# A change to a kernel

A Trainium2 kernel in Tile. Each change is traced through the code before it is run; then its result is given, and at the end why.

## The inputs

From the reference program:

~~~python
D_MODEL = 1024
BATCH = 1
SEQ = 1024
DEPTH = 1
DEC_BATCH = 8
DEC_SEQ = 8
PAST_LEN = 8192
PAGE_SIZE = 128
GROUP_W = D_MODEL // 4
MIX_W = 4 * GROUP_W
RET_HEADS = 4
RET_DK = GROUP_W // RET_HEADS
RET_DV = GROUP_W // RET_HEADS
RET_CHUNK = 64
ROPE_BASE = 10000.0
HG_HEADS = 4
HG_DK = GROUP_W // HG_HEADS
HG_DV = GROUP_W // HG_HEADS
HG_CHUNK = 16
HG_MIN_FORGET = 1e-30
SSD_HEADS = 4
SSD_HEADDIM = GROUP_W // SSD_HEADS
SSD_GROUPS = 2
SSD_STATE = 128
SSD_CONV = 4
SSD_CHUNK = 128
SSD_CONV_DIM = GROUP_W + 2 * SSD_GROUPS * SSD_STATE
S5_CH = 16
S5_GROUPS = GROUP_W // S5_CH
S5_STATE = 64
D_FF = 4 * D_MODEL
IN_COLS = 8 * GROUP_W + GROUP_W + SSD_CONV_DIM + SSD_HEADS + GROUP_W
EPS = 1e-6
kernel_name = 'hybrid_retention_hgrn2_ssd_s5_step'
_first_inputs = setup_inputs
_narrow_inputs = setup_inputs
~~~

The reference program's inputs, by name, type and shape:

~~~text
x_prompt: float32 [1, 1024, 1024]
x_sample: float32 [8, 8, 1024]
state_ret: float32 [1, 8, 4, 64, 64]
state_hgrn: float32 [1, 8, 4, 64, 64]
state_ssd: float32 [1, 8, 4, 128, 64]
state_ssd_conv: float32 [1, 8, 3, 768]
state_s5_re: float32 [1, 8, 16, 64]
state_s5_im: float32 [1, 8, 16, 64]
norm_mix: float32 [1, 1024]
w_in: float32 [1, 1024, 3332]
w_out: float32 [1, 1024, 1024]
hg_lb_logits: float32 [1, 256]
ssd_conv_w: float32 [1, 4, 768]
ssd_conv_b: float32 [1, 768]
ssd_dt_bias: float32 [1, 4]
ssd_a_log: float32 [1, 4]
ssd_d: float32 [1, 4]
ssd_norm: float32 [1, 256]
s5_a_re: float32 [1, 16, 64]
s5_a_im: float32 [1, 16, 64]
s5_log_dt: float32 [1, 16]
s5_b_re: float32 [1, 16, 64, 16]
s5_b_im: float32 [1, 16, 64, 16]
s5_c_re: float32 [1, 16, 16, 64]
s5_c_im: float32 [1, 16, 16, 64]
s5_d: float32 [1, 256]
s5_glu_w: float32 [1, 256, 256]
s5_glu_b: float32 [1, 256]
norm_mlp: float32 [1, 1024]
w_up: float32 [1, 1024, 4096]
w_down: float32 [1, 4096, 1024]
norm_final: float32 [1024]
~~~

## The kernel

This version passes the check below. Parts that the changes do not touch are left out, as marked.

~~~python
import math
from contextlib import ExitStack
import numpy as np
import concourse.bass as bass
import concourse.tile as tile
from concourse import mybir
from concourse._compat import with_exitstack
F32 = mybir.dt.float32
F32R = mybir.dt.float32r
I32 = mybir.dt.int32
U8 = mybir.dt.uint8
AF = mybir.ActivationFunctionType
OP = mybir.AluOpType
AX = mybir.AxisListType
PSUM = bass.MemoryType.PSUM
DRAM = bass.MemoryType.DRAM
NT = 1088
NP = 1024
TILES = [(t * 128, 128) for t in range(8)] + [(1024, 64)]
CHUNKS = [(0, 384), (384, 384), (768, 320)]
HALF = 544
PARTS = [(0, 288), (288, 256)]
QS = [(544, 288), (0, 288), (832, 256), (288, 256)]
EPS = 1e-6
COL = {'rq': 0, 'rk': 256, 'rv': 512, 'rg': 768, 'hq': 1024, 'hf': 1280, 'hi': 1536, 'hgate': 1792,
       'sz': 2048, 'sxbc': 2304, 'sdt': 3072, 'su': 3076}
IN_COLS = 3332
LOG_GAMMA = [math.log(1.0 - 2.0 ** (-5.0 - h)) for h in range(4)]
SEQ = ('qqqiiiiiii', 'BBBBiiBvvvBBvBvvBvvvBkkkkAAkkskkkxCxsBxxxsxxxxAsAAxxAssxxxxsAxxsAxxAAA', 'ooCoooooCooCCoCCooooooCooCoooCoooCooooooopppppppppCppppppppppppppppppppppppp')
ORDER = ([8, 0, 1, 2, 3, 4, 5, 6, 7], [0, 1, 2, 3, 4, 5, 6, 7, 8])
RW = 'tile'
PE_, PX_, PW_ = 2000, 0, 2000
BA, BT, BP = 2, 2, 2
NW, NSO, NSG = 9, 6, 2
RINGS = {'it': 4, 'scT': 2, 'qk': 2, 'ps': 2, 'qpk': 2, 'kh': 2, 'kst': 2, 'p0': 1, 'qh': 2, 'os': 2, 'sq': 1, 'mixt': 1,
         'ox': 1, 'S': 2, 'xbc': 2, 'qz': 2, 'z': 2, 'e': 2, 'smk': 1, 'v1': 1, 'v2': 1, 'xd': 1, 'btk': 1, 'y': 2,
         'csq': 1, 'cmix': 1, 'cox': 1, 'ST': 2}
NPL = 3
GROUPS = (2, 3, 3, 3, 3, 2)
AHEAD = 400
ND1, ND2 = 16, 12
def constants():
    c = {}
    p = np.arange(128)
    ident = np.eye(128, dtype=np.float32)
    ctri = (p[:, None] <= p[None, :]).astype(np.float32)
    q = np.arange(64)
    same = (q[:, None] // 8) == (q[None, :] // 8)
    ctri_s = np.zeros((128, 64), np.float32)
    ctri_s[:64] = (same & (q[:, None] <= q[None, :])).astype(np.float32)
    bmask = np.zeros((128, 8), np.float32)
    bmask[:64] = (q[:, None] // 8) == np.arange(8)[None, :]
    frac = np.arange(32, dtype=np.float32) * np.float32(1.0 / 31.0)
    angle = np.float32(1.0) / (10000.0 ** frac.astype(np.float64)).astype(np.float32)
# ... lines 55 to 91 left out
def tile_hybrid_trunk(ctx: ExitStack, tc: tile.TileContext, I, O, C):
    nc = tc.nc
    V, S, G, T = nc.vector, nc.scalar, nc.gpsimd, nc.tensor
    def pool(name, bufs=1, **k):
        return ctx.enter_context(tc.tile_pool(name=name, bufs=bufs, **k))
# ... lines 97 to 101 left out
    ps = psx.enter_context(tc.tile_pool(name='ps', bufs=2, space=PSUM))
    inp = ctx.enter_context(ExitStack())
    wp = inp.enter_context(tc.tile_pool(name='wp', bufs=1))
    st = inp.enter_context(tc.tile_pool(name='st', bufs=2))
    def early(n):
        return tc.high_priority(offset=n) if n >= 0 else tc.high_priority()
    def act(out, in_, func=AF.Copy, **k):
        S.activation(out, in_, func, **k)
    def tt(out, a, b, op, eng=None):
        (eng or V).tensor_tensor(out, a, b, op=op)
    def mul(out, a, b, eng=None):
        tt(out, a, b, OP.mult, eng)
    def add(out, a, b, eng=None):
        tt(out, a, b, OP.add, eng)
    def sub(out, a, b, eng=None):
        tt(out, a, b, OP.subtract, eng)
    def stt(out, a, s, b, op0, op1):
        V.scalar_tensor_tensor(out, a, s, b, op0=op0, op1=op1)
    def ts(out, a, s1, s2=None, op0=OP.mult, op1=None, eng=None):
        if op1 is None:
            (eng or V).tensor_scalar(out, a, s1, None, op0=op0)
        else:
            (eng or V).tensor_scalar(out, a, s1, s2, op0=op0, op1=op1)
    def bc(ap, shape):
        return ap.to_broadcast(shape)
    def rsqrt(out, src, scale, eps, shape):
        p, n = shape
        a = sm_p.tile([128, 16], F32, tag='rsa', name='rsa')[:p, :n]
        y = sm_p.tile([128, 16], F32, tag='rsy', name='rsy')[:p, :n]
        w = sm_p.tile([128, 16], F32, tag='rsw', name='rsw')[:p, :n]
# ... lines 132 to 140 left out
    def ring(tag, shape, name=None):
        return work['p'].tile(list(shape), F32, tag=tag, name=name or tag, bufs=RINGS[tag])
    def ringc(tag, shape):
        return work['c'].tile(list(shape), F32, tag=tag, name=tag, bufs=RINGS[tag])
    def so(name, shape=(128, 512)):
        return st.tile(list(shape), F32, tag='so', name=name, bufs=NSO)
    def sg_(name, shape=(128, 512), dt=F32):
        return st.tile(list(shape), dt, tag='sg', name=name, bufs=NSG)
    ident = pers.tile([128, 128], F32, name='ident')
    nc.sync.dma_start(ident, C['ident'])
    gate = sm_p.tile([128, 1], F32, name='gate', bufs=1)
    G.memset(gate, 0.0)
    act(gate, gate, AF.Sigmoid)
    gmix = pers.tile([128, 8], F32, name='gmix')
    small = pers.tile([128, 287], F32, name='small')
# ... lines 156 to 161 left out
    lev = pers.tile([128, 6, 64], U8, name='lev')
    ss = pers.tile([128, 16], F32, name='ss')
    rstd = pers.tile([128, 16], F32, name='rstd')
    nrstd = pers.tile([128, 16], F32, name='nrstd')
    R1 = pers.tile([128, NT], F32, name='R1')
    gmlp = pers.tile([128, 8], F32, name='gmlp')
    one = pers.tile([128, 1], F32, name='one')
    HH = pers.tile([128, 8, NT], F32R, tag='HH', name='HH', bufs=1)
    HL = pers.tile([128, 8, NT], F32R, tag='HL', name='HL', bufs=1)
    xp = I['x_prompt'].rearrange('o t d -> (o t) d')
    xs = I['x_sample'].rearrange('b t d -> (b t) d')
    XT = {}
    def fetch_x(t):
        m = 2 if 0 < t < 7 else 1
        xt = work['p'].tile([128, 2, 1024], F32, tag='u8', name='xt', bufs=2)
        if t < 8:
            nc.sync.dma_start(xt[:, :m], xp[t * 128:(t + m) * 128].rearrange('(a p) d -> p a d', p=128))
        else:
            nc.sync.dma_start(xt[:64, 0], xs)
        for j in range(m):
            XT[t + j] = xt[:, j]
    def load_x(t):
        t0, n = TILES[t]
        xt = XT[t]
        for hf in range(2):
            pt = ps.tile([128, 4, 128], F32, tag=('tr', 'pm')[hf], name='pt', bufs=2)
# ... lines 188 to 192 left out
        s2 = sm_p.tile([128, 2], F32, tag='s2', name='s2')
# ... lines 194 to 199 left out
    def row_rstd():
        for a in range(0, 9, 4):
            pt = ps.tile([128, 4, 128], F32, tag='tr', name='pt', bufs=BT)
            m = min(4, 9 - a)
            for t in range(a, a + m):
                n = TILES[t][1]
                T.transpose(pt[:, t - a, :n], bc(rstd[:n, t:t + 1], [n, 128]), ident[:n, :n])
            w = sum(TILES[t][1] for t in range(a, a + m))
            act(R1[:, a * 128:a * 128 + w], pt.rearrange('p a b -> p (a b)')[:, :w])
    w_in = I['w_in'].rearrange('o k c -> (o k) c')
    def load_w(*cols):
# ... lines 211 to 213 left out
        for k in range(0, 8, per):
            raw = wp.tile([128, 520], F32, tag='raw', name='raw', bufs=3)
            hi = wp.tile([128, 520], F32R, tag='whi', name='whi', bufs=NW)
            lo = wp.tile([128, 520], F32R, tag='wlo', name='wlo', bufs=NW)
# ... lines 218 to 229 left out
    def proj_tok(w, t, n):
        t0, m = TILES[t]
        acc = ps.tile([128, 512], F32, tag='acc', name='acc', bufs=BA)
        for k in range(8):
            hi, lo = w[k]
            T.matmul(acc[:m, :n], HH[:, k, t0:t0 + m], hi[:, :n], start=k == 0, stop=False)
            T.matmul(acc[:m, :n], HH[:, k, t0:t0 + m], lo[:, :n], start=False, stop=False)
            T.matmul(acc[:m, :n], HL[:, k, t0:t0 + m], hi[:, :n], start=False, stop=k == 7)
        return acc
    def proj_feat(w, c0, ci):
        a, n = CHUNKS[ci]
        acc = ps.tile([128, 512], F32, tag='acc', name='acc', bufs=BA)
        for k in range(8):
            hi, lo = w[k]
            T.matmul(acc[:, :n], hi[:, c0:c0 + 128], HH[:, k, a:a + n], start=k == 0, stop=False)
            T.matmul(acc[:, :n], hi[:, c0:c0 + 128], HL[:, k, a:a + n], start=False, stop=False)
            T.matmul(acc[:, :n], lo[:, c0:c0 + 128], HH[:, k, a:a + n], start=False, stop=k == 7)
        return acc
    mix_d = dram.tile([8, 128, NT], F32, name='mix_d')
    x_d = dram.tile([8, 128, NT], F32, name='x_d')
    def to_mix(g, t, y, tag):
        t0, n = TILES[t]
        pt = ps.tile([128, 4, 128], F32, tag='tr', name='pt', bufs=BT)
        for j in range(2):
            T.transpose(pt[:, j, :n], y[:n, j * 128:(j + 1) * 128], ident[:n, :n])
        m = ring(tag, (128, 2, 128))
        act(m[:, :, :n], pt[:, :2, :n])
        nc.sync.dma_start(mix_d[2 * g:2 * g + 2, :, t0:t0 + n].rearrange('a p n -> p a n'), m[:, :, :n])
    def h4(ap):
        return ap.rearrange('p (h d) -> p h d', h=4)
    def per_head(ap, n):
        return bc(ap[:, :, None], [n, 4, 64])
    SCR = {}
    def scratch(key, i, shape):
        SCR[key, i] = dram.tile(list(shape), F32, name=f'{key}{i}_d')
        return SCR[key, i]
    def in_gated(key, w, t):
        t0, n = TILES[t]
        acc = proj_tok(w, t, 512)
        with early(PE_):
            v, sg = so('vg'), sg_('sg')
            act(v[:n, :256], acc[:n, :256], scale=rstd[:n, t:t + 1])
            act(sg[:n, :256], acc[:n, 256:], AF.Sigmoid, scale=rstd[:n, t:t + 1])
            stt(v[:n, 256:], acc[:n, 256:], rstd[:n, t:t + 1], sg[:n, :256], OP.mult, OP.mult)
            nc.sync.dma_start(scratch(key, t, (128, 512))[:n], v[:n])
    def in_z(w, t):
        t0, n = TILES[t]
        acc = proj_tok(w, t, 260)
        with early(PE_):
            z, sg = so('z'), sg_('sg')
            act(sg[:n, :256], acc[:n, :256], AF.Sigmoid, scale=rstd[:n, t:t + 1])
            stt(z[:n, :256], acc[:n, :256], rstd[:n, t:t + 1], sg[:n, :256], OP.mult, OP.mult)
            ts(dt[:n, 4 * t:4 * t + 4], acc[:n, 256:260], rstd[:n, t:t + 1])
            nc.sync.dma_start(scratch('z', t, (128, 256))[:n], z[:n, :256])
# ... lines 284 to 319 left out
    def row_bc(ap, n):
        return bass.AP(tensor=ap.tensor, offset=ap.offset, ap=[[0, 128], [1, n]])
    def h4(ap):
        return ap.rearrange('p (h d) -> p h d', h=4)
    def per_head(ap, n):
        return bc(ap[:, :, None], [n, 4, 64])
    def sample_pairs(po, state, qz, kt, vt, fin, out):
        px = ps.tile([128, 2, 512], F32, tag='sc', name='px', bufs=1)
        for p in range(2):
            s0, sn = so('s0', (128, 8, 64)), so('sn', (128, 8, 64))
            for par in range(2):
                nc.sync.dma_start(s0[64 * par:64 * par + 64], state[0, :, 2 * p + par].rearrange('b k v -> k b v'))
            for b in range(8):
                T.matmul(px[:64, 0, p * 128 + b * 16:p * 128 + b * 16 + 16], s0[:, b], qz[:, 2 * p:2 * p + 2, b * 8:b * 8 + 8],
                         start=True, stop=True, skip_group_check=True)
            for par in range(2):
                h, r = 2 * p + par, slice(64 * par, 64 * par + 64)
                vx = sg_('vx', (64, 8, 64))
                mul(vx, bc(vt[:64, None, h * 64:h * 64 + 64], [64, 8, 64]), bc(bmask[:64, :, None], [64, 8, 64]), eng=G)
                pu = ps.tile([128, 4, 128], F32, tag='tr', name='pt', bufs=BT).rearrange('p a b -> p (a b)')
                T.matmul(pu, kt[:64, p * 128:p * 128 + 128], vx.rearrange('p b d -> p (b d)'), start=True, stop=True)
                fin(h, r, sn[r], s0[r], pu[r].rearrange('p (b d) -> p b d', b=8))
                nc.sync.dma_start(out[0, :, h].rearrange('b k v -> k b v'), sn[r])
        ox = ring('ox', (64, 4, 64))
        for p in range(2):
            act(ox[:, 2 * p:2 * p + 2].rearrange('p c (b t) -> p c b t', t=8),
                px[:64, 0, p * 128:p * 128 + 128].rearrange('p (b c t) -> p c b t', c=2, t=8))
        for h in range(4):
            T.matmul(po[:64, h * 64:h * 64 + 64], ox[:, h], ident[:64, :64], start=h == 0, stop=False, skip_group_check=True)
    def pipe(tile_, order):
        run = []
        for t in order:
            for g in run:
                next(g, None)
            g = tile_(t)
            next(g)
            run = (run + [g])[-3:]
            yield
        for _ in range(2):
            for g in run:
                next(g, None)
            yield
    def late_mix(t, y):
        t0, n = TILES[t]
        pt = ps.tile([128, 4, 128], F32, tag='tr', name='pt', bufs=BT)
        for j in range(2):
            T.transpose(pt[:, j, :n], y[:n, j * 128:(j + 1) * 128], ident[:n, :n])
        MH2, ML2 = work['late']
        act(MH2[:, :, t0:t0 + n], pt[:, :2, :n])
        sub(ML2[:, :, t0:t0 + n], pt[:, :2, :n], MH2[:, :, t0:t0 + n].bitcast(F32))
    def group_A():
        SBD = [ring('S', (128, 2, 128)) for i in range(2)]
        for s in SBD:
            G.memset(s, 0.0)
        def tile_(t):
            t0, n = TILES[t]
            vt = ring('it', (128, 512))
            nc.sync.dma_start(vt[:n], SCR['vg', t][:n])
            qk = ring('qk', (128, 512))
            nc.sync.dma_start(qk[:n], SCR['qk', t][:n])
            pt = ps.tile([128, 4, 128], F32, tag='tr', name='pt', bufs=BT)
            for j in range(4):
                T.transpose(pt[:, j, :n], qk[:n, j * 128:(j + 1) * 128], ident[:n, :n])
            qT = ring('ps', (128, 4, 128))
            act(qT[:, :, :n], pt[:, :, :n])
            sc = ps.tile([128, 2, 512], F32, tag='sc', name='a_sc', bufs=1)
# ... lines 386 to 394 left out
            po = ps.tile([128, 512], F32, tag='pm', name='a_po', bufs=BP)
            if t < 8:
                U = po[:, 256:].rearrange('p (a b) -> p a b', a=2)
# ... lines 398 to 401 left out
                def fin(h, r, sn, s0, pu):
                    add(sn, pu, s0)
                    act(sn, sn, scale=gam[r, h // 2:h // 2 + 1])
# ... lines 405 to 434 left out
            mu = sm_p.tile([128, 4], F32, tag='mu', name='mu')
# ... lines 436 to 441 left out
            vs = sm_p.tile([128, 4], F32, tag='vs', name='vs')
            V.tensor_reduce(vs[:n], h4(sq[:n]), axis=AX.X, op=OP.add)
            yield
            rr = sm_p.tile([128, 4], F32, tag='rr', name='rr')
# ... lines 446 to 449 left out
            yield
        yield from pipe(tile_, ORDER[0])
    def group_B():
        SBD = [ring('S', (128, 2, 128)) for i in range(2)]
        SCT = [ring('scT', (128, 4, 128)) for i in range(2)]
        SCS = work['p'].tile([64, 4, 64], F32, name='b_scs', bufs=1)
        KH = [ring('kh', (128, 2, 128)) for _ in range(2)]
        QZ = [ring('qz', (128, 512)) for _ in range(2)]
# ... lines 458 to 462 left out
        def tile_(t):
# ... lines 464 to 474 left out
            def halves(ap, hh):
                v = ap.rearrange('p b (m two h) -> p b m two h', two=2, h=hh)
                return v[:, :, :, 0, :], v[:, :, :, 1, :]
# ... lines 478 to 487 left out
            for hh in levels:
# ... lines 489 to 509 left out
                if slot % 4 == 0:
                    sc = ps.tile([128, 2, 512], F32, tag='sc', name='b_scp', bufs=1)
# ... lines 512 to 532 left out
            pt = ps.tile([128, 4, 128], F32, tag='tr', name='pt', bufs=BT)
# ... lines 534 to 538 left out
            d0 = sm_p.tile([128, 4], F32, tag='d0', name='d0')
            act(d0[:n], pt[:n, 2, :4])
            yield
            po = ps.tile([128, 512], F32, tag='pm', name='b_po', bufs=BP)
            if t < 8:
                U = po[:, 256:].rearrange('p (a b) -> p a b', a=2)
# ... lines 545 to 548 left out
                def fin(h, r, sn, s0, pu):
                    tot = pre.rearrange('p a (b t) -> p a b t', t=8)[r, h // 2, :, 7:8]
                    mul(sn, s0, bc(tot, [64, 8, 64]), eng=G)
                    add(sn, sn, pu)
# ... lines 553 to 579 left out
            vs = sm_p.tile([128, 4], F32, tag='vs', name='vs')
            V.tensor_reduce(vs[:n], h4(sq[:n]), axis=AX.X, op=OP.add)
            yield
            rr = sm_p.tile([128, 4], F32, tag='rr', name='rr')
# ... lines 584 to 587 left out
            yield
        yield from pipe(tile_, ORDER[0])
    def in_xbc():
        cw = st.tile([128, 6, 4], F32, name='c_cw', bufs=1)
        for j in range(4):
            nc.sync.dma_start(cw[:, :, j], I['ssd_conv_w'][0, j].rearrange('(b p) -> p b', p=128))
        cb = st.tile([128, 6], F32, name='c_cb', bufs=1)
        nc.sync.dma_start(cb, I['ssd_conv_b'][0].rearrange('(b p) -> p b', p=128))
        halo = st.tile([128, 6, 24], F32, name='c_halo', bufs=1)
        cs = I['state_ssd_conv'][0].rearrange('b j c -> (b j) c')
        for q in range(2):
            cst = so('c_cst', (32, 384))
            nc.sync.dma_start(cst[:24], cs[:, 384 * q:384 * q + 384])
            pt = ps.tile([128, 4, 128], F32, tag='tr', name='pt', bufs=BT)
# ... lines 602 to 604 left out
        last = st.tile([128, 6, 27], F32, name='c_last', bufs=1)
        prev = st.tile([128, 6, 3], F32, name='c_prev', bufs=1)
# ... lines 607 to 640 left out
        for q in range(2):
            lt = so('c_lt', (32, 384))
            pt = ps.tile([128, 4, 128], F32, tag='tr', name='pt', bufs=BT)
# ... lines 644 to 649 left out
    def group_C():
        dtb, alog, dsk = (work['c'].tile([128, 4], F32, name='c_' + x, bufs=1) for x in ('dtb', 'alog', 'dsk'))
# ... lines 652 to 654 left out
        nw = work['c'].tile([128, 256], F32, name='c_nw', bufs=1)
        nc.sync.dma_start(nw, row_bc(I['ssd_norm'], 256))
        ones = work['c'].tile([128, 128], F32, name='c_ones', bufs=1)
        G.memset(ones, 1.0)
        nexp = work['c'].tile([128, 4], F32, name='c_nexp', bufs=1)
        act(nexp, alog, AF.Exp)
        ts(nexp, nexp, -1.0)
        def sm(name, n=36):
            return work['c'].tile([128, n], F32, name='c_' + name, bufs=1)
        def v9(ap):
            return ap.rearrange('p (t h) -> p t h', h=4)
# ... lines 666 to 683 left out
        pb = ps.tile([128, 4, 128], F32, tag='tr', name='pt', bufs=BT).rearrange('p a b -> p (a b)')
# ... lines 685 to 700 left out
        pt = ps.tile([128, 4, 128], F32, tag='tr', name='pt', bufs=BT)
# ... lines 702 to 704 left out
        bs_d = dram.tile([36, 128], F32, name='bs_d')
        nc.sync.dma_start(bs_d, bsr[:36])
        ST = [ringc('ST', (128, 256)) for i in range(2)]
        yield
        def tile_(t):
# ... lines 710 to 717 left out
            sc = ps.tile([128, 512], F32, tag='tr', name='c_sc', bufs=2)[:, None]
# ... lines 719 to 729 left out
            pt = ps.tile([128, 4, 128], F32, tag='tr', name='pt', bufs=BT)
# ... lines 731 to 733 left out
            v1, v2, xd, btk = (ringc(x, (128, 256)) for x in ('v1', 'v2', 'xd', 'btk'))
            xps = h4(pt[:n, :2, :].rearrange('p a b -> p (a b)'))
            mul(h4(v1[:n]), xps, per_head(delta[:n, 4 * t:4 * t + 4], n))
            mul(h4(xd[:n]), xps, per_head(dsk[:n], n))
            act(btk[:n], pt[:n, 2:4, :].rearrange('p a b -> p (a b)'))
            mul(h4(v2[:n]), h4(v1[:n]), per_head(wl[:n, 4 * t:4 * t + 4], n), eng=G)
            yield
            po = ps.tile([128, 512], F32, tag='pm', name='c_po', bufs=BP)
            for h in range(4):
                T.matmul(po[:n, h * 64:h * 64 + 64], e[:n, h, :n], v1[:n, h * 64:h * 64 + 64],
                         start=h == 0, stop=True, skip_group_check=True)
            if t == 8:
                def cs(shape):
                    return work['stage'].tile(list(shape), F32, tag='cs', name='cs', bufs=4)
                px = ps.tile([128, 512], F32, tag='tr', name='px', bufs=2)[:, None]
                for p in range(2):
                    s0 = [cs((128, 4, 128)) for _ in range(2)]
                    for bh in range(2):
                        for par in range(2):
                            nc.sync.dma_start(s0[bh][:, :, 64 * par:64 * par + 64],
                                              I['state_ssd'][0, 4 * bh:4 * bh + 4, 2 * p + par].rearrange('b k v -> k b v'))
                        for b in range(4):
                            o = p * 64 + bh * 32 + b * 8
                            T.matmul(px[:, 0, o:o + 8], s0[bh][:, b], ct[:, p, bh * 32 + b * 8:bh * 32 + b * 8 + 8],
                                     start=True, stop=True, skip_group_check=True)
                    for par in range(2):
                        h = 2 * p + par
                        vx, sn = cs((64, 8, 64)), cs((128, 8, 64))
                        mul(vx, bc(v2[:64, None, h * 64:h * 64 + 64], [64, 8, 64]), bc(bmask[:64, :, None], [64, 8, 64]), eng=G)
                        pu = ps.tile([128, 4, 128], F32, tag='tr', name='pt', bufs=BT).rearrange('p a b -> p (a b)')
                        T.matmul(pu, btk[:64, p * 128:p * 128 + 128], vx.rearrange('p b d -> p (b d)'), start=True, stop=True)
                        ev = etots.rearrange('p (b h) -> p b h', h=4)[:, :, h:h + 1]
                        for bh in range(2):
                            mul(sn[:, 4 * bh:4 * bh + 4], s0[bh][:, :, 64 * par:64 * par + 64],
                                bc(ev[:, 4 * bh:4 * bh + 4], [128, 4, 64]), eng=G)
                        add(sn, sn, pu.rearrange('p (b d) -> p b d', b=8))
                        nc.sync.dma_start(O['s_ssd'][0, :, h].rearrange('b k v -> k b v'), sn)
                ox = ringc('cox', (128, 2, 64))
                act(ox, px[:, 0, :128].rearrange('p (a b) -> p a b', a=2))
                for p in range(2):
                    T.matmul(po[:64, 256 + p * 128:384 + p * 128], ox[:, p], ident, start=False, stop=False,
                             skip_group_check=True)
            y = ringc('y', (128, 256))
            if t > 0:
                if t < 8:
                    for g in range(2):
                        T.matmul(po[:n, 256 + g * 128:384 + g * 128], ct[:, g], ST[t % 2][:, g * 128:g * 128 + 128],
                                 start=False, stop=True, skip_group_check=True)
                mul(h4(y[:n]), h4(po[:n, 256:]), per_head(eb[:n, 4 * t:4 * t + 4], n))
                add(y[:n], y[:n], xd[:n], eng=G)
                add(y[:n], y[:n], po[:n, :256])
            else:
                add(y[:n], xd[:n], po[:n, :256])
            if t < 8:
                U = ps.tile([128, 512], F32, tag='pm', name='c_U', bufs=BP)[:, :256].rearrange('p (a b) -> p a b', a=2)
                for g in range(2):
                    T.matmul(U[:, g, :], btk[:n, g * 128:g * 128 + 128], v2[:n, g * 128:g * 128 + 128],
                             start=g == 0, stop=True, skip_group_check=True)
                sn = ST[(t + 1) % 2]
                Uf = U.rearrange('p a b -> p (a b)')
                if t == 0:
                    act(sn, Uf)
                else:
                    mul(h4(sn), h4(ST[t % 2]), per_head(etot[:, 4 * t:4 * t + 4], 128), eng=G)
                    add(sn, sn, Uf)
                if t == 7:
                    nc.sync.dma_start(O['p_ssd'][0, 0].rearrange('h k v -> k h v'), h4(sn))
            mul(y[:n], y[:n], zt[:n], eng=G)
            sq = ringc('csq', (128, 256))
            act(sq[:n], y[:n], AF.Square)
            vs = sm_p.tile([128, 4], F32, tag='vs', name='vs')
            V.tensor_reduce(vs[:n, :2], sq[:n].rearrange('p (g d) -> p g d', g=2), axis=AX.X, op=OP.add)
            yield
            rr = sm_p.tile([128, 4], F32, tag='rr', name='rr')
            rsqrt(rr[:n, :2], vs[:n, :2], 1.0 / 128, EPS, (n, 2))
            for g in range(2):
                c = slice(g * 128, g * 128 + 128)
                stt(y[:n, c], y[:n, c], rr[:n, g:g + 1], nw[:n, c], OP.mult, OP.mult)
            late_mix(t, y)
            yield
        yield from pipe(tile_, ORDER[1])
    low = pers.tile([128, 2], F32, name='b_low')
    oml = pers.tile([128, 2], F32, name='b_oml')
    def group_D(wu):
        def d2(name, shape=(128, 4, 132)):
            m = int(np.prod(shape[1:]))
            tag, nb = ('d2', ND2) if m > 256 else ('d1', ND1)
            return work['p'].tile(list(shape), F32, tag=tag, name=name, bufs=nb)
        cell = work['p'].tile([128, 64, 16], F32, name='d_cell', bufs=1)
        used = [0]
        def nt(m=1):
            a = cell[:, used[0]:used[0] + m, :]
            used[0] += m
            return a[:, 0] if m == 1 else a.rearrange('p a b -> p (a b)')
        lam = {}
        nat = d2('d_nat', (16, 4, 128))
        for i, nm in enumerate(('s5_a_re', 's5_a_im')):
            for c in range(2):
                nc.sync.dma_start(nat[:16, i, 64 * c:64 * c + 64], I[nm][0])
        ldt = nt()
        nc.sync.dma_start(ldt, row_bc(I['s5_log_dt'], 16))
        pt = ps.tile([128, 4, 128], F32, tag='tr', name='pt', bufs=BT)
        lre, lim = nt(), nt()
        for i in range(2):
            T.transpose(pt[:, i, :16], nat[:16, i, :], ident[:16, :16])
        act(lre, pt[:, 0, :16])
        act(lim, pt[:, 1, :16])
        def rnd(out, x, scale):
            ts(out, x, scale, 12582912.0, OP.mult, OP.add)
            ts(out, out, 12582912.0, op0=OP.subtract)
        wide = [nt(3) for _ in range(4)]
        def exp_(out, x, c):
            n, r, p_, w = (a[:, :c] for a in wide)
            ts(x, x, -87.0, 88.0, OP.max, OP.min)
            rnd(n, x, 1.4426950408889634)
            stt(r, n, -0.693359375, x, OP.mult, OP.add)
            stt(r, n, 2.12194440e-4, r, OP.mult, OP.add)
            ts(p_, r, 1.0 / 5040)
            for c in (1.0 / 720, 1.0 / 120, 1.0 / 24, 1.0 / 6, 0.5, 1.0):
                stt(p_, p_, c, r, OP.add, OP.mult)
            ts(w.bitcast(I32), n, 127.0, op0=OP.add)
            ts(w.bitcast(I32), w.bitcast(I32), 23, op0=OP.logical_shift_left)
            stt(out, p_, 1.0, w, OP.add, OP.mult)
# ... lines 857 to 908 left out
        pw = work['p'].tile([128, 2, 8, 16], F32, name='d_pw', bufs=1)
        wa = work['p'].tile([128, 4, 16], F32, name='d_wa', bufs=1)
# ... lines 911 to 922 left out
        E = []
# ... lines 924 to 960 left out
        def gb(ap):
            return bc(ap[:, :, None], [128, 16, 16])
# ... lines 963 to 969 left out
        for i in range(2):
# ... lines 971 to 974 left out
            pt = ps.tile([128, 4, 128], F32, tag='tr', name='pt', bufs=BT)
# ... lines 976 to 986 left out
        for i in range(2):
# ... lines 988 to 991 left out
            pt = ps.tile([128, 4, 128], F32, tag='tr', name='pt', bufs=BT)
# ... lines 993 to 997 left out
        u_d = dram.tile([16, 16, 8, 136], F32, name='u_d')
        for m in range(2):
            uf = work['p'].tile([128, 8, 136], F32, tag='u8', name='d_u', bufs=2)
# ... lines 1001 to 1008 left out
        UT = []
# ... lines 1010 to 1014 left out
        yg = work['p'].tile([128, 8, 16, 16], F32, tag='u8', name='d_yg', bufs=2)
        ygs = work['p'].tile([8, 8, 16, 16], F32, tag='u8', name='d_ygs', bufs=2)
# ... lines 1017 to 1024 left out
        def double(c, s, w, m, e):
            ecb, esb = (bc(x[:, :, None], [128, 16, m]) for x in e)
            lo, hi = slice(0, m), slice(m, 2 * m)
            mul(c[:, :, hi], c[:, :, lo], ecb)
            mul(w[:, :, lo], s[:, :, lo], esb)
            sub(c[:, :, hi], c[:, :, hi], w[:, :, lo])
            mul(s[:, :, hi], s[:, :, lo], ecb)
            mul(w[:, :, lo], c[:, :, lo], esb)
            add(s[:, :, hi], s[:, :, hi], w[:, :, lo])
# ... lines 1034 to 1037 left out
        pwr = work['p'].tile([128, 2, 8, 16], F32, name='d_pwr', bufs=1)
# ... lines 1039 to 1042 left out
        def outer(out, a, b, eng=None):
            mul(out, bc(a[:, :, None, :], [128, 4, 8, 16]), bc(b.rearrange('p t g -> p g t')[:, :, :, None], [128, 4, 8, 16]),
                eng=eng)
        def gelu(src, n, dst):
            y2, sg = d2('d_y2', (128, 512)), d2('d_sg', (128, 512))
            act(y2[:n], src[:n], AF.Square)
            ts(y2[:n], y2[:n], 0.044715, 1.0, OP.mult, OP.add)
            mul(y2[:n], y2[:n], src[:n])
            act(sg[:n], y2[:n], AF.Sigmoid, scale=2.0 * math.sqrt(2.0 / math.pi))
            mul(dst, src[:n].rearrange('p (g t c) -> p g t c', g=4, t=8), sg[:n].rearrange('p (g t c) -> p g t c', g=4, t=8))
        ygr = work['p'].tile([128, 512], F32, name='d_ygr', bufs=1)
        G.memset(ygr, 0.0)
        for q in range(4):
# ... lines 1056 to 1060 left out
            pf = ps.tile([128, 4, 128], F32, tag='tr', name='pt', bufs=BT)
            pk = ps.tile([128, 512], F32, tag='pm', name='d_pk', bufs=BP)
# ... lines 1063 to 1066 left out
            fb = work['p'].tile([128, 4, 192], F32, tag='d3', name='d_fb', bufs=2)
# ... lines 1068 to 1071 left out
            MM = d2('d_M', (128, 8, 4, 16))
# ... lines 1073 to 1088 left out
            pw_ = ps.tile([128, 2, 512], F32, tag='sc', name='d_pw_', bufs=1)
# ... lines 1090 to 1112 left out
            py = ps.tile([128, 512], F32, tag='pm', name='d_py', bufs=BP)
            pys = ps.tile([128, 512], F32, tag='pm', name='d_pys', bufs=BP)
# ... lines 1115 to 1123 left out
            pws = ps.tile([128, 4, 128], F32, tag='tr', name='pt', bufs=BT)
# ... lines 1125 to 1135 left out
        pt = ps.tile([128, 4, 128], F32, tag='tr', name='pt', bufs=BT)
# ... lines 1137 to 1150 left out
        pt = ps.tile([128, 4, 128], F32, tag='tr', name='pt', bufs=BT)
# ... lines 1152 to 1161 left out
        YT = {(k, nh): d2('d_yT', (128, 8, 64)) for k in range(2) for nh in range(2)}
# ... lines 1163 to 1165 left out
        for t in range(0, 8, 2):
            pt = ps.tile([128, 4, 128], F32, tag='tr', name='pt', bufs=BT)
# ... lines 1168 to 1173 left out
        pt = ps.tile([128, 4, 128], F32, tag='tr', name='pt', bufs=BT)
# ... lines 1175 to 1178 left out
        for nh in range(3):
            n = 512 if nh < 2 else 64
            for o in range(2):
                pg = ps.tile([128, 512], F32, tag='pm', name='d_pg', bufs=BP)
# ... lines 1183 to 1193 left out
    dt = pers.tile([128, 36], F32, name='c_dt')
    G.memset(dt, 0.0)
    def spill_x():
        for k in range(8):
            for a, n in CHUNKS:
                x = so('xf')
                add(x[:, :n], HH[:, k, a:a + n].bitcast(F32), HL[:, k, a:a + n].bitcast(F32), eng=G)
                nc.sync.dma_start(x_d[k, :, a:a + n], x[:, :n])
            yield
    def each(f, n, *cols):
        w = load_w(*cols)
        for i in (range(n) if n < 9 else ORDER[0]):
            f(w, i)
            yield
# ... lines 1208 to 1212 left out
    def run(seq):
        for k in seq:
            next(gens[k], None)
    with tc.tile_pool(name='wD', bufs=2, side='right', reuse_waits=RW) as p:
# ... lines 1217 to 1231 left out
        group_D(wu)
        run(SEQ[0])
    mixers = ctx.enter_context(ExitStack())
    work['p'] = mixers.enter_context(tc.tile_pool(name='wC', bufs=2, side='right', reuse_waits=RW))
    work['c'] = work['p']
    with tc.tile_pool(name='wA', bufs=2, side='right', reuse_waits=RW) as p:
        work['p'] = p
        run(SEQ[1])
    inp.close()
    work['p'] = work['c']
    def load_mix(k, p, hi, lo):
        mf = p.tile([128, NT], F32, tag='mf', name='mf', bufs=2)
        nc.sync.dma_start(mf, mix_d[k])
        for a, n in CHUNKS:
            act(hi[:, a:a + n], mf[:, a:a + n])
            sub(lo[:, a:a + n], mf[:, a:a + n], hi[:, a:a + n].bitcast(F32))
    def load_out(d, ks, p, bufs=2):
        n = len(ks)
        raw = p.tile([128, n, 128], F32, tag='oraw', name='oraw')
# ... lines 1251 to 1258 left out
        whi = p.tile([128, n, 128], F32R, tag='ohi', name='ohi', bufs=bufs)
        wlo = p.tile([128, n, 128], F32R, tag='olo', name='olo', bufs=bufs)
# ... lines 1261 to 1263 left out
    def out_mm(acc, w, parts):
        for i, (hi, lo) in enumerate(parts):
            T.matmul(acc, w[0][:, i], hi, start=i == 0, stop=False)
            T.matmul(acc, w[0][:, i], lo, start=False, stop=False)
            T.matmul(acc, w[1][:, i], hi, start=False, stop=i == len(parts) - 1)
    LATE, EARLY = (4, 5), (6, 7, 2, 3, 0, 1)
    HF = pers.tile([128, 8, NT], F32, tag='HH', name='HF', bufs=1)
    late = mixers.enter_context(tc.tile_pool(name='late', bufs=2, side='right', reuse_waits=RW))
    work['stage'] = late
    work['late'] = HL[:, 6:8], late.tile([128, 2, NT], F32R, name='ML2', bufs=1)
    def out_early():
        with tc.tile_pool(name='o1', bufs=2, reuse_waits=RW) as o1:
            ML = o1.tile([128, 6, NT], F32R, name='ML', bufs=1)
# ... lines 1277 to 1279 left out
            for d in range(8):
                w = load_out(d, EARLY, o1)
                xk = o1.tile([128, NT], F32, tag='mf', name='xk', bufs=2)
                nc.sync.dma_start(xk, x_d[d])
                for a, n in CHUNKS:
                    acc = ps.tile([128, 512], F32, tag='acc', name='acc', bufs=BA)[:, :n]
# ... lines 1286 to 1288 left out
    x1_d = dram.tile([8, 128, NT], F32, name='x1_d')
    t4_d = dram.tile([4, 128, HALF], F32, name='t4_d')
    h_d = dram.tile([16, 128, 7, HALF], F32, name='h_d')
    w_up, w_down = I['w_up'][0], I['w_down'][0]
    def out_late():
# ... lines 1294 to 1315 left out
        for u in range(32):
            qi, d = u // 8, u % 8
            a, n = QS[qi]
            acc = ps.tile([128, 512], F32, tag=('acc', 'pm')[u % 2], name='acc', bufs=BA)[:, :n]
# ... lines 1320 to 1329 left out
    def squares(qi):
        a, n = QS[qi]
        s = pair()
        for d in range(0, 8, 2):
            sq = pair() if d else s
            act(sq[:, :, :n], HF[:, d:d + 2, a:a + n], AF.Square)
            if d:
                add(s[:, :, :n], s[:, :, :n], sq[:, :, :n], eng=G)
        return s
    def factors(*parts):
# ... lines 1340 to 1342 left out
        rc = sm_p.tile([128, 6], F32, tag='rf', name='rf')[:, :k]
# ... lines 1344 to 1359 left out
        for c, (qi, _) in enumerate(parts):
# ... lines 1361 to 1364 left out
        for c, (qi, _) in enumerate(parts):
# ... lines 1366 to 1369 left out
    gens['p'] = out_late()
    cut = SEQ[2].rindex('o') + 1
    run(SEQ[2][:cut])
    xh = ctx.enter_context(tc.tile_pool(name='xh', bufs=1))
    XH = xh.tile([128, 2, 8, HALF], F32R, name='XH')
    XHF = XH.rearrange('p h k n -> p (h k n)')
    XLF = HL.rearrange('p k n -> p (k n)')
    XL = XLF.rearrange('p (h k n) -> p h k n', h=2, k=8)
    up = ctx.enter_context(ExitStack())
    up0 = up.enter_context(tc.tile_pool(name='up0', bufs=1, reuse_waits=RW))
    def pair():
        return up0.tile([128, 2, 288], F32, tag='cp', name='cp', bufs=5)
    def cp():
        return pair().rearrange('p a n -> p (a n)')[:, :HALF]
    def split(w, src, eng=None):
        act(w[:, 0], src)
        sub(w[:, 1], src, w[:, 0].bitcast(F32), eng=eng)
        return w
    def raw_up(j):
        out = []
        for h in range(2):
            raw = up0.tile([128, 4, 256], F32, tag='uraw', name='uraw', bufs=2)
            nc.scalar.dma_start(raw, w_up[h * 512:h * 512 + 512, j * 256:j * 256 + 256].rearrange('(a p) c -> p a c', p=128))
            out.append(raw)
        return out
    count = [0]
    def wring():
        count[0] += 1
        p, tag = (up0, 'w') if (count[0] - 1) % 8 < 4 else (upr, 'w2')
        return p.tile([128, 2, 4, 128], F32R, tag=tag, name='wu', bufs=4)
    def wform(src):
        return split(wring(), src)
    def plain_up(j):
        raw = raw_up(j)
        return [[wform(raw[h][:, :, i * 128:i * 128 + 128]) for h in range(2)] for i in range(2)]
    pair()
    WP = [plain_up(0)]
    run(SEQ[2][cut:])
    mixers.close()
    psx.close()
    upr = up.enter_context(tc.tile_pool(name='upr', bufs=1, reuse_waits=RW))
# ... lines 1411 to 1413 left out
    def bank(tag=None):
        banks[0] ^= 1
        return ps2.tile([128, 1024], F32, tag='acc%d' % (banks[0] if tag is None else tag), name='acc', bufs=2)
    def both(acc):
        return acc[:, 512 - PARTS[0][1]:512 + PARTS[1][1]]
    ORD = (0, 1, 2, 3, 4, 6, 5)
    BANK = (0, 1, 0, 2, 0, 0, 2)
    FIRST = (True, True, False, True, False, False, False)
    def mms(acc, W, X, first):
        for i, (w, x) in enumerate(zip(W, X)):
            T.matmul(acc, w[0], x[0], start=first and i == 0, stop=False, skip_group_check=True)
            T.matmul(acc, w[0], x[1], start=False, stop=False, skip_group_check=True)
            T.matmul(acc, w[1], x[0], start=False, stop=i == len(W) - 1, skip_group_check=True)
    def wparts(W):
        return [(W[:, 0, k], W[:, 1, k]) for k in range(W.shape[2])]
    def htile():
        return upr.tile([128, 2, 576], F32, tag='h', name='h', bufs=4)
# ... lines 1431 to 1444 left out
    T3 = ctx.enter_context(tc.tile_pool(name='t3', bufs=1, side='right', reuse_waits=RW)).tile([128, 2, 4, HALF], F32R, name='T3')
    sums = {}
    def raw_x(c, kk):
        o, n = PARTS[c]
        xq = upr.tile([128, 5, 288], F32, tag='xq', name='xq', bufs=2)
        for h in range(2):
            nc.sync.dma_start(xq[:, 1 + 2 * h:3 + 2 * h, :n],
                              x1_d[kk + 4 * h].rearrange('p (s n) -> p s n', s=2)[:, :, o:o + n])
        return xq
    first_x = [raw_x(0, 0)]
    ng = upr.tile([128, 8], F32, name='ng')
    ts(ng, gmlp, -1.0)
    def sums_x(c):
        o, n = PARTS[c]
        for kk in range(4):
# ... lines 1460 to 1468 left out
            if not sums:
                sums[0] = pers.tile([128, 2, 4, 2, HALF], F32R, tag='HH', name='T12', bufs=1)
# ... lines 1471 to 1474 left out
    def t4_x(c):
        o, n = PARTS[c]
        t4 = upr.tile([128, 5, 288], F32, tag='xq', name='xq', bufs=2)[:, :4, :n]
        nc.sync.dma_start(t4, t4_d[:, :, o:o + n].rearrange('k p n -> p k n'))
        for kk in range(0, 4, 2):
            h, l = XH[:, 1, kk:kk + 2, o:o + n], XL[:, 1, kk:kk + 2, o:o + n]
            act(h, t4[:, kk:kk + 2])
            sub(l, t4[:, kk:kk + 2], h.bitcast(F32))
    for _ in gens['p']:
        pass
    hs = {}
    def plain(a, n, j):
        half, c = a // HALF, int(n == 256)
        o = PARTS[c][0]
        acc = bank()
        for i in range(2):
            for h in range(2):
                mms(acc[:, 512 - n + i * n:512 + i * n], wparts(WP[j][i][h]),
                    [(XH[:, half, k, o:o + n], XL[:, half, k, o:o + n]) for k in range(4 * h, 4 * h + 4)], h == 0)
        return acc[:, 512 - n:512 + n]
# ... lines 1495 to 1558 left out
    def xform(f, o, n):
        if f in (2, 3):
            return [tuple(sums[0][:, q, kk, 3 - f, o:o + n] for q in range(2)) for kk in range(4)]
        if f == 4:
            return [tuple(T3[:, i, kk, o:o + n] for i in range(2)) for kk in range(4)]
        half, k0 = {0: (0, 0), 1: (0, 4), 5: (1, 0), 6: (1, 4)}[f]
        return [(XH[:, half, k, o:o + n], XL[:, half, k, o:o + n]) for k in range(k0, k0 + 4)]
    def stmp():
        s = upr.tile([128, 5, 288], F32, tag='xq', name='S', bufs=2).rearrange('p a b -> p (a b)')
        return [s[:, i * 512:i * 512 + 512].rearrange('p (a b) -> p a b', a=4) for i in range(2)]
    def up_raw(j):
        ra, rb = raw_up(j)
        return ra[:, :, :128], rb[:, :, :128], ra[:, :, 128:], rb[:, :, 128:]
    for j in range(NPL, 16):
        store = (nc.sync if j < 15 else nc.scalar).dma_start
        W = dict(zip(ORD, wforms(*up_raw(j), stmp, lambda src, f: wform(src), (G, G, V, G))))
        B, U = {}, {}
        hp = [upr.tile([128, 2, 576], F32, tag='h', name='h', bufs=4)[:, :, :HALF] for _ in range(4)]
        H = {1: hp[0][:, 0], 5: hp[0][:, 1], 4: hp[3][:, 0], 6: hp[3][:, 1]}
# ... lines 1578 to 1609 left out
    ACC = pers.tile([128, 8, 2, HALF], F32, tag='HH', name='ACC', bufs=1)
    def down_ap(j, n, m):
        return w_down[j * 256:(j + n) * 256, m * 256:m * 256 + 256].rearrange('(f p) c -> p f c', p=128)
    def blocks(raw):
        return raw[:, 0::2, :128], raw[:, 1::2, :128], raw[:, 0::2, 128:], raw[:, 1::2, 128:]
# ... lines 1615 to 1617 left out
        def form(src, eng=None):
            return split(place(n), src, eng)
# ... lines 1620 to 1630 left out
    OUT = {0: (0, 0), 1: (0, 0), 2: (0, 1), 3: (1, 1), 4: (1, 1), 5: (1, 0), 6: (0, 1)}
    swap = [0]
    def down(X, ms, forms, fresh, hook=lambda f: None):
        swap[0] ^= 1
        B = {}
# ... lines 1636 to 1653 left out
    X = {}
    with early(AHEAD):
        raws = []
        for m in range(2):
            raw = up0.tile([128, 4, 256], F32, tag='uraw', name='uraw', bufs=2)
            nc.sync.dma_start(raw, down_ap(0, n0, m))
            raws.append(raw)
        for f, place in zip(ORD, (XLF[:, :G2], XLF[:, G2:2 * G2], XHF[:, :G2], XHF[:, G2:2 * G2], T3F[:, :G2], XLF[:, 3 * G2:],
                                  XHF[:, 3 * G2:])):
            X[f] = place.rearrange('p (q j n) -> p q j n', q=2, j=n0)
            st = upr.tile([128, 5, 288], F32, tag='xq', name='hs', bufs=2).rearrange('p a b -> p (a b)')
# ... lines 1665 to 1667 left out
    for m, eng in enumerate((V, G)):
        W = forms_down(raws[m], n0, lambda n: wring()[:, :, :n], ACC[:, 6 + m, 0], eng)
        if m == 0:
            with early(AHEAD):
                W = iter(list(W))
# ... lines 1673 to 1675 left out
    SZ = 2 * 3 * HALF
    turn = [0]
    for i in range(2):
        dn.tile([128, 6, 256], F32, tag='draw%d' % i, name='draw', bufs=1)
    dn.tile([128, 768], F32, tag='S', name='S', bufs=2)
    dn.tile([128, 2, 3, 128], F32R, tag='wd', name='wd', bufs=8)
    dn.tile([128, HALF], F32, tag='hs', name='hs', bufs=4)
    fin = dn.tile([128, 2, 2, 288], F32, name='fin')
    H1, H2, H3 = T3F[:, :SZ], dn.tile([128, SZ], F32R, name='H2'), dn.tile([128, SZ], F32R, name='H3')
    def down_w(j, n, m, place=lambda n: dn.tile([128, 2, 3, 128], F32R, tag='wd', name='wd', bufs=8)[:, :, :n]):
        turn[0] ^= 1
        raw = dn.tile([128, 6, 256], F32, tag='draw%d' % turn[0], name='draw', bufs=1)[:, :2 * n]
        nc.sync.dma_start(raw, down_ap(j, n, m))
        return forms_down(raw, n, place, dn.tile([128, 768], F32, tag='S', name='S', bufs=2))
    def staged():
        return dn.tile([128, HALF], F32, tag='hs', name='hs', bufs=4)
    PLACES = [H2, H3, XLF[:, :SZ], XHF[:, :SZ], H1, XLF[:, 2 * G2:2 * G2 + SZ], XHF[:, 2 * G2:2 * G2 + SZ]]
    def hform(j, n, f):
        w = PLACES[ORD.index(f)][:, :2 * n * HALF].rearrange('p (q j n) -> p q j n', q=2, j=n)
        for i in range(n):
            st = staged()
            nc.sync.dma_start(st, h_d[j + i, :, f])
            act(w[:, 0, i], st)
            sub(w[:, 1, i], st, w[:, 0, i].bitcast(F32))
        return w
    j = 0
    for g, n in enumerate(GROUPS[:-1]):
        n1 = GROUPS[g + 1]
        Y = {}
        def hook(f):
            Y[f] = hform(j + n, n1, f)
# ... lines 1707 to 1715 left out
        X = Y
# ... lines 1717 to 1723 left out
    def place(n):
        w = next(it, None)
        return dn.tile([128, 2, 3, 128], F32R, tag='wd', name='wd', bufs=8)[:, :, :n] if w is None else w
# ... lines 1727 to 1733 left out
    def square(v, n):
        sq = dn.tile([128, 768], F32, tag='S', name='sq', bufs=2)[:, :576].rearrange('p (a b) -> p a b', a=2)[:, :, :n]
        act(sq, v, AF.Square)
        return sq
    def start_sum(c):
        o, n = PARTS[c]
        s = fin[:, c, :, :n]
        act(s, ACC[:, 0, :, o:o + n], AF.Square)
        for d in range(1, 4):
            add(s, s, square(ACC[:, d, :, o:o + n], n), eng=G)
        return s
    def last(c, s):
        o, n = PARTS[c]
        B = {}
# ... lines 1748 to 1765 left out
    def finish(c, s, rest):
# ... lines 1767 to 1771 left out
        rf = sm_p.tile([128, 6], F32, tag='rg', name='rf')
# ... lines 1773 to 1783 left out
        for i, (h, q, m) in enumerate(pieces):
            turn[0] ^= 1
            yt = dn.tile([128, 6, 256], F32, tag='draw%d' % turn[0], name='yt', bufs=1)[:, :4].rearrange('p a b -> p (a b)')
# ... lines 1787 to 1806 left out
_INS = ['x_prompt', 'x_sample', 'state_ret', 'state_hgrn', 'state_ssd', 'state_ssd_conv', 'state_s5_re',
# ... lines 1808 to 1810 left out
_OUTS = [('y_prompt', (1, 1024, 1024)), ('y_sample', (8, 8, 1024)),
# ... lines 1812 to 1815 left out
def kernel(**inputs):
    import concourse.bacc as _bacc
    from concourse.bass_utils import run_bass_kernel_spmd as _run
    nc = _bacc.Bacc("TRN2", target_bir_lowering=False, num_devices=1)
    arrays, ins, consts, outs = {}, {}, {}, {}
    def give(into, name, a):
        a = np.ascontiguousarray(a)
        arrays[f"in_{name}_dram"] = a
        into[name] = nc.dram_tensor(f"in_{name}_dram", a.shape, mybir.dt.from_np(a.dtype), kind="ExternalInput").ap()
# ... lines 1825 to 1828 left out
    for i, (name, shape) in enumerate(_OUTS):
        outs[name] = nc.dram_tensor(f"out_{i}_dram", shape, F32, kind="ExternalOutput").ap()
# ... lines 1831 to 1835 left out
~~~

## The check

Each version is built for the chip and then run in the instruction-level simulator with its race detector on. The run must end, and the outputs must be finite and agree with the reference within bounds. A version can fail by a data race, a semaphore race, a deadlock, NaN or inf, wrong values, a read of memory that it has not written, or a refusal by the build. The simulator fills memory that was never written with NaN and refuses most reads of bytes that still belong to an earlier tile. Tile gives a tile its slot at its first write; tiles of one tag take their slots in the order in which the code first writes them, while other ready work may be reordered; a deadlock over slots is found when the kernel is built.

## Change 1, to the kernel above

~~~diff
--- before.py
+++ after.py
@@ -26,7 +26,7 @@
        'sz': 2048, 'sxbc': 2304, 'sdt': 3072, 'su': 3076}
 IN_COLS = 3332
 LOG_GAMMA = [math.log(1.0 - 2.0 ** (-5.0 - h)) for h in range(4)]
-SEQ = ('qqqiiiiiii', 'BBBBiiBvvvBBvBvvBvvvBkkkkAAkkskkkxCxsBxxxsxxxxAsAAxxAssxxxxsAxxsAxxAAA', 'ooCoooooCooCCoCCooooooCooCoooCoooCooooooopppppppppCppppppppppppppppppppppppp')
+SEQ = ('qqqiiiiiii', 'BBBBiiBvvvBBvBvvBvvvBkkkkAAkkskkkxCxsBxxxsxxxxAsAAxxAssxxxxsAxxsAxxAAA', 'ooCoooooCooCCoCCooooooCooCoooCoooCoCoCoCoCoCoCoCCpppppppppCppppppppppppppppppppppppp')
 ORDER = ([8, 0, 1, 2, 3, 4, 5, 6, 7], [0, 1, 2, 3, 4, 5, 6, 7, 8])
 RW = 'tile'
 PE_, PX_, PW_ = 2000, 0, 2000
@@ -756,6 +756,7 @@
                             o = p * 64 + bh * 32 + b * 8
                             T.matmul(px[:, 0, o:o + 8], s0[bh][:, b], ct[:, p, bh * 32 + b * 8:bh * 32 + b * 8 + 8],
                                      start=True, stop=True, skip_group_check=True)
+                        yield
                     for par in range(2):
                         h = 2 * p + par
                         vx, sn = cs((64, 8, 64)), cs((128, 8, 64))
@@ -768,6 +769,7 @@
                                 bc(ev[:, 4 * bh:4 * bh + 4], [128, 4, 64]), eng=G)
                         add(sn, sn, pu.rearrange('p (b d) -> p b d', b=8))
                         nc.sync.dma_start(O['s_ssd'][0, :, h].rearrange('b k v -> k b v'), sn)
+                        yield
                 ox = ringc('cox', (128, 2, 64))
                 act(ox, px[:, 0, :128].rearrange('p (a b) -> p a b', a=2))
                 for p in range(2):
~~~

### Trace

1. Hunks, in order.
   - `SEQ[2]`: the tail after the tenth `C` becomes seven `oC` pairs and one more `C`; the count of `o` is unchanged. It touches only generator issue order.
   - Inside `for bh in range(2)` of tile 8 of `group_C`, after the `for b` loop, a `yield` is added. Live across it: `px` (tag 'tr', 2 slots), `po` (tag 'pm'), `s0` (tag 'cs', 4 slots of 2 KiB).
   - At the end of `for par in range(2)`, after the `O['s_ssd']` DMA, a `yield` is added. Live across it: `px`, `po`, `s0`.

2. Yields in tile 8. The printed ones were three: after `mul(h4(v2[:n])...)`, after `V.tensor_reduce(vs[:n, :2]...)`, and after `late_mix(t, y)`. The first new `yield` has the indentation of `for b`, so it runs once per `bh`: 2 per `p`. The second runs once per `par`: 2 per `p`. Two values of `p` give 8 new yields. Tile 8 now needs 3 resumptions plus 8, so the eleventh resumption is the one that issues `late_mix`.

3. How many resumptions does `pipe` give? `ORDER[1]` is 0 to 8, so tile 8 is last. Its first resumption is `next(g)` after `g = tile_(t)`. Then `for _ in range(2): for g in run: next(g, None)` gives two more. That is 3 in all. Middle tile 4 gets its first resumption and three more as it stays in `run[-3:]`, enough for its three yields. Tile 8 had exactly enough before: the third resumption reached `late_mix`.

4. Does the longer `SEQ[2]` supply the missing resumptions? `group_C` yields once before its tiles, then `pipe` yields 9 and 2: 12 in all. `SEQ[1]` has one `C`; the old `SEQ[2]` had ten, then one among the `p`: 12, which agrees. The new string has eight more `C` before the first `p`, so 20 in all. But `run(seq)` calls `next(gens[k], None)` on `group_C`, and each call goes through `pipe`, which still holds `range(2)`. After the twelfth call `pipe` ends, `yield from pipe(tile_, ORDER[1])` returns, and the extra calls meet an exhausted generator and return `None` silently. The string cannot push tile 8 further.

5. Tile 8 by hand. Resumption 1 stops after `v2`. Resumption 2 issues the four `po` matmuls, allocates `px`, loads `s0[0]`, issues four matmuls and stops at `bh` 0. Resumption 3 does `bh` 1 and stops. Never issued: every `vx`, `pu`, `sn`, all four `O['s_ssd']` DMAs, `ox`, the second half of `po`, `y`, and `late_mix(8, y)`. The state output of the samples is therefore never written by these lines.

6. What reads the missing bytes? `late_mix` writes `MH2[:, :, t0:t0 + n]` and `ML2[...]`; tile 8 is columns 1024 to 1087. `MH2` is `HL[:, 6:8]`, which keeps old `HL` values there. `ML2` is a fresh tile of pool `late`, opened on the right after `wA` closed, so its columns 1024 to 1087 lie over space that earlier pools used. Only `late_mix` is printed as a writer. The reader is in `out_late`, whose body is partly left out, but `QS` holds `(832, 256)`, covering 832 to 1087, and `LATE` is (4, 5), which this pair serves. Output tiles for the sample tokens need those columns.

7. Could slots of 'tr' deadlock first? In the final rounds tile 7 issues `late_mix(7)` before tile 8 takes `px`. Tile 8 then allocates no further 'tr' tile, and the last use of `px` is a matmul with no later reader, so its release waits on nothing unissued. The 'cs' ring takes 2 of 4 slots. No cycle appears in the printed lines.

8. Does the moved `cut` matter? `rindex('o') + 1` still comes after all `o` calls; the trailing `CC` falls into the second `run`, on an exhausted generator. That closes.

9. Forecast: tile 8 is abandoned on every schedule. First met is the read of `ML2` columns 1024 to 1087, bytes this tile never wrote and which probably still belong to an earlier tile, during the late projection. The unwritten sample state output shows only at the end. If those bytes were virgin, it would still be a read of memory that was not written.

Verdict before the run: it reads memory that it has not written, or goes out of bounds (chance of passing: 2 in 100).

### Result

The version read memory that it had not written, or went out of bounds.

~~~text
RuntimeError: Attempt to read data for sbuf tensor ML2_6078 (id: 915) accessed memory that's potentially conflicting with
  - qk_5864 (line 142, id: 878)
~~~

## Trying a fix

Steps 3 and 5 found it: `pipe` ends tile 8 before `late_mix`, so the read of `ML2_6078` meets bytes still belonging to `qk_5864`, allocated at line 142. The repair must supply ten tail rounds for `group_C`, leaving groups A and B at two.

~~~diff
--- before.py
+++ after.py
@@ -347,5 +347,5 @@
         for h in range(4):
             T.matmul(po[:64, h * 64:h * 64 + 64], ox[:, h], ident[:64, :64], start=h == 0, stop=False, skip_group_check=True)
-    def pipe(tile_, order):
+    def pipe(tile_, order, tail=2):
         run = []
         for t in order:
@@ -356,5 +356,5 @@
             run = (run + [g])[-3:]
             yield
-        for _ in range(2):
+        for _ in range(tail):
             for g in run:
                 next(g, None)
@@ -814,5 +814,5 @@
             late_mix(t, y)
             yield
-        yield from pipe(tile_, ORDER[1])
+        yield from pipe(tile_, ORDER[1], 10)
     low = pers.tile([128, 2], F32, name='b_low')
     oml = pers.tile([128, 2], F32, name='b_oml')
~~~

`group_C` now yields 1 + 9 + 10 = 20 times, matching one `C` in `SEQ[1]` and 19 in `SEQ[2]`. Tile 8's eleventh resumption falls on the `C` after nine `p`, where `late_mix(8, y)` stood originally. The risk is that `px`, `po` and `s0` live across `o` calls, and two resumptions follow the opening of `xh` and `up0`. The 'tr' and 'cs' first-write order among tile 8's own tiles is unchanged, so a deadlock is unlikely. Chance of passing: 86 in 100.

The patched version passed the check.

The pass confirms that the patch cures the fault; it was not run on a chip. `SEQ` is untouched and both `yield` lines stay, so nothing of the change is given up, and groups A and B keep two tail rounds. One number in the forecast is false: after the last `o`, `SEQ[2]` holds `CCpppppppppC`, so three resumptions of `group_C`, not two, follow the opening of `xh` and `up0`. The forecast about deadlock also rested on left-out lines: the bodies of `out_early` and `out_late` are printed only in part, so the slots they take while `px` and `po` are live cannot all be read there. No other printed place needs mending.

## Why change 1 failed

The deciding rule comes from the code: a generator emits nothing beyond the `yield` at which its last resumption stops, and a driver with a fixed number of rounds fixes how often its last item is resumed. Before the change the three yields of tile 8 matched three resumptions, which protected these lines. On a chip the results would be wrong as well (not run): stale columns of `MH2` and `ML2` would enter the sample outputs and `O['s_ssd']` would stay unwritten by these lines.

The trace in hindsight. The forecast was right. Steps 3 to 5 decided it, and they hold. The recount agrees: 8 new yields, 12 yields in `group_C`, 20 `C`, and 832 + 256 = 1088.

Step 6 rested on the left-out body of `out_late`, and the "probably" of step 9 about an earlier tile was a guess; the message settles the latter with `qk`. Step 7's doubt about slots is settled too: the build gave a program that ran as far as this read. The second fault, the unissued `O['s_ssd']` DMAs, is absent from the patched version, whose eight extra tail rounds issue them.

To carry over. When `yield` lines are added to a generator driven by a fixed number of rounds, count the resumptions its last item receives and compare them with its yields. Extra calls from outside do not help if an inner driver ends first and `next(..., None)` hides it.
